# A change to a kernel

A Trainium2 kernel in raw Bass. Each change is traced through the code before it is run; then its result is given, and at the end why.

## The inputs

From the reference program:

~~~python
D_MODEL = 1024
BATCH = 1
SEQ = 512
DEPTH = 2
N_META = 16
NORM_EPS = 1e-6
SSM_D_INNER = 2 * D_MODEL
SSM_HEAD_DIM = 64
SSM_HEADS = SSM_D_INNER // SSM_HEAD_DIM
SSM_GROUPS = 4
SSM_HEADS_PER_GROUP = SSM_HEADS // SSM_GROUPS
SSM_STATE = 128
SSM_CONV = 4
SSM_CHUNK = 256
SSM_CONV_DIM = SSM_D_INNER + 2 * SSM_GROUPS * SSM_STATE
SSM_IN_DIM = SSM_D_INNER + SSM_CONV_DIM + SSM_HEADS
SB_HEAD_DIM = 64
SB_HEADS = D_MODEL // SB_HEAD_DIM
SB_WIDTH = SB_HEADS * SB_HEAD_DIM
SB_Q_BLOCK = 128
D_FF = 256 * ((8 * D_MODEL // 3 + 255) // 256)
FFN_CONV = 3
CHUNK = 64
LEFT_CHUNKS = 8
BAND = LEFT_CHUNKS + 1
ATTN_HEAD_DIM = 64
ATTN_HEADS = D_MODEL // ATTN_HEAD_DIM
MAX_REL = 256
DN_HEAD_DIM = 128
DN_HEADS = D_MODEL // DN_HEAD_DIM
DN_WIDTH = DN_HEADS * DN_HEAD_DIM
CONV_K = 4
D_FF_2 = 4 * D_MODEL
EPS = 1e-6
N_MIXERS = 2
N_ATTN_LAYERS = (DEPTH + 1) // 2
N_DN_LAYERS = DEPTH // 2
_drawn_inputs = setup_inputs
def setup_inputs(seed=0):
    out = dict(first_inputs(seed))
    for name, value in second_inputs(seed + 1).items():
        if name != "x":
            out[name + "_2"] = value
    return out
def setup_inputs(seed=0):
    import zlib
    import numpy as np
    out = dict(_drawn_inputs(seed))
    spreads = {}
    factors = {'kv_norm': 4.79,
     'sb_norm': 8.0,
     'ffn_norm': 2.884,
     'ffn_conv_b': 2.796,
     'attn_norm_2': 8.0,
     'attn_rel_bias_2': 4.111,
     'dn_norm_2': 3.619,
     'dn_head_norm_2': 6.276,
     'mlp_norm_2': 3.118,
     'final_norm_2': 2.872}
    for name, (base, spread) in spreads.items():
        noise = np.random.default_rng([zlib.crc32(name.encode()), seed]).standard_normal(out[name].shape)
        drawn = base * np.exp(spread * noise) if base else spread * noise
        out[name] = jnp.asarray(drawn.astype(out[name].dtype))
    for name, factor in factors.items():
        out[name] = (out[name] * factor).astype(out[name].dtype)
    return out
~~~

## The kernel

This version passes the check below. Parts that the changes do not touch are left out, as marked.

~~~python
from contextlib import ExitStack
import concourse.bass as bass
from concourse import mybir
F32 = mybir.dt.float32
F32R = mybir.dt.float32r
ACT = mybir.ActivationFunctionType
ALU = mybir.AluOpType
AX = mybir.AxisListType.X
P = 128
D = 1024
KT = D // P
META = 16
# ... lines 13 to 73 left out
def build_program(nc, slabs, params, x_in, rel_in, consts_in, out):
    ctx = ExitStack()
    with ctx:
# ... lines 77 to 161 left out
        def slab_lo(dve, s, i=0):
            n = s + AHEAD
            dve.wait_ge(S("w_hi"), n + 1 + 4 * i)
            dve.tensor_tensor(w_low[:, n % RING, :], w_raw[:, n % RING, :],
                              w_high[:, n % RING, :].bitcast(F32), ALU.subtract).then_inc(S("w_lo"), 1)
        def lows_begin(eng, name):
            eng.wait_ge(S("w_lo"), SLAB0[name] + AHEAD)
        def lows_pool(pool, name):
            lows_begin(pool, name)
            steps(pool, name, lambda j, i: slab_lo(pool, SLAB0[name] + j, i))
# ... lines 172 to 276 left out
        def residual_dve(dve, name, T, split=None, join=False):
            s0, kgs = SLAB0[name], KGS[name]
            for u in range(KT):
                for kg in range(kgs):
                    s = s0 + u * kgs + kg
                    if s + AHEAD < N_SLABS:
                        slab_lo(dve, s)
# ... lines 284 to 304 left out
        def residual_act(act, name, T, n=None, split=None, join=False, first=0):
            s0, kgs = SLAB0[name], KGS[name]
            for u in range(KT):
# ... lines 308 to 317 left out
                elif n == 9:
# ... lines 319 to 370 left out
        def ffn_dve(dve, layer, n, split):
# ... lines 372 to 375 left out
            for r, k in enumerate(FFN_ROUNDS):
# ... lines 377 to 384 left out
                def body(j, i):
# ... lines 386 to 388 left out
                    if r:
                        slab_lo(dve, SLAB0[name] + j, i)
# ... lines 391 to 435 left out
        def mlp_dve(dve, layer, n, split):
            stats_dve(dve, n)
            for r in range(MT // KT):
# ... lines 439 to 447 left out
                def body(j, i):
                    slab_lo(dve, SLAB0[name] + j, i)
# ... lines 450 to 497 left out
        def scaled_stage_dve(dve, name, dst, T, scale=None):
            def body(j, i):
                slab_lo(dve, SLAB0[name] + j, i)
# ... lines 501 to 784 left out
        def ssd_dve(dve):
            for kt in range(KT):
                split_lo(dve, 0, kt, "ssd_norm", LA)
                if kt == 3:
                    slab_lo(dve, 1 - AHEAD)
            dve.wait_ge(S("consts_loaded"), 16)
            stats_dve(dve, 0)
            slab_lo(dve, SLAB0["dt"])
# ... lines 793 to 880 left out
            for j in range(XT):
                slab_lo(dve, Z0 + j)
# ... lines 883 to 895 left out
            for hh in range(SSM_HEADS):
# ... lines 897 to 903 left out
                if hh >= FIRST_OUT:
                    if hh % 2 == 0:
                        slab_lo(dve, OUT_S + (hh - FIRST_OUT) // 2)
# ... lines 907 to 919 left out
            for w in range(SSM_HEADS - FIRST_OUT, 4 * KT):
                if w % 2 == 0:
                    slab_lo(dve, OUT_S + w // 2)
# ... lines 923 to 926 left out
                elif w == 21:
# ... lines 928 to 931 left out
                elif w == 22:
                    group_lo(last, 2)
                    group_lo(last, 3)
                elif w > 3 * KT:
# ... lines 936 to 1004 left out
        def sb_pe(pe):
            gemm(pe, "k", xh, xl, LA, ready=(S("x_lo"), 16), norm=2)
            def v_half(f, half, bank):
                s = SV + 2 * f
                if half == 0:
# ... lines 1010 to 1012 left out
                    elif f > 1:
# ... lines 1014 to 1202 left out
        def sb_dve(dve):
            stats_dve(dve, 2)
            for j in range(KT):
                slab_lo(dve, SLAB0["k"] + j)
# ... lines 1207 to 1264 left out
            slab_lo(dve, SV)
            slab_lo(dve, SV + 1)
            take_v(0, V_BANK[0])
            slab_lo(dve, SV + 2)
# ... lines 1269 to 1271 left out
            slab_lo(dve, SV + 3)
# ... lines 1273 to 1278 left out
            for hh in range(NH):
# ... lines 1280 to 1282 left out
                slab_lo(dve, SV + 4 + hh)
# ... lines 1284 to 1290 left out
                elif hh % 2:
# ... lines 1292 to 1295 left out
            for u in range(KT):
                if u % 2 == 0:
                    slab_lo(dve, SLAB0["sb_out1"] + u // 2)
# ... lines 1299 to 1389 left out
        def slabs_begun(hh):
            begun = []
            for q in range(3 * hh, 3 * hh + 3):
                if q % 2 == 0:
                    begun.append(SR + AHEAD_UNITS + q // 2 if q < SLOTS else SLAB0["rel_out0"] + (q - SLOTS) // 2)
            return begun
        def rel_pe(pe):
# ... lines 1397 to 1404 left out
            def v_transposes(f):
                pe.wait_ge(S("tile_taken"), TR0 + 3 * f + 2 + 3)
                for i in range(4):
                    mm = pe.transpose(ps[:, 3, P * i:P * i + P], v_row[:, P * i:P * i + P], ident[:])
                mm.then_inc(S("rel_vt"), 1)
            def scores(hh):
                f, po = hh // 2, 64 * (hh % 2)
                if hh % 2 == 0:
                    pe.wait_ge(S("tile_taken"), TR0 + 3 * f + 2 + 2)
                    pe.wait_ge(S("swapped"), 64 * (KT + f + 1))
                if hh:
                    pe.wait_ge(S("rel_biased"), 4 * hh)
                own, other = slice(po, po + 64), slice(64 - po, P - po)
                def block(i):
                    n, (bk, c) = P * (i + 1), S_AT[i]
                    if i in (1, 2):
                        q, k = rel_q[other, P * (i - 1):P * i], rel_k[other, 0:n]
                    else:
                        q, k = X[own, f, P * i:P * i + P], X[own, 8 + f, 0:n]
                    return pe.matmul(ps[:, bk, c:c + n], q, k, start=True, stop=True, skip_group_check=True)
                block(1).then_inc(S("block1"), 1)
                block(3).then_inc(S("rel_scores"), 1)
                block(2).then_inc(S("rel_scores_other"), 1)
                pe.wait_ge(S("block1"), 16 + hh + 1)
                block(0).then_inc(S("rel_scores"), 1)
            def transposes(hh):
                if hh:
                    pe.wait_ge(S("rel_ta"), hh)
                    pe.wait_ge(S("rel_tb"), hh)
                pe.wait_ge(S("rel_vt_taken"), hh // 2 + 1)
                pe.wait_ge(S("rel_prob"), hh + 1)
                for j in range(4):
                    bk, c = T_AT[j]
                    for i in range(j, 4):
                        mm = pe.transpose(ps[:, bk, c + P * (i - j):c + P * (i - j + 1)],
                                          prob[:, hh % 2, POFF[i] + P * j:POFF[i] + P * j + P], ident[:])
                mm.then_inc(S("rel_t"), 1)
            def values(p):
                if p:
                    pe.wait_ge(S("rel_o"), p)
                else:
                    pe.wait_ge(S("tile_taken"), TR0 + AHEAD_UNITS + 2)
                pe.wait_ge(S("rel_ta"), 2 * p + 2)
                pe.wait_ge(S("rel_tb"), 2 * p + 2)
                for j in range(4):
                    n = SEQ - P * j
                    for z in range(2):
                        hh = 2 * p + z
                        mm = pe.matmul(ps[64 * z:64 * z + 64, O_BANK, P * j:SEQ], B[:, j, 64 * hh:64 * hh + 64],
                                       probT[:, z, TOFF[j]:TOFF[j] + n], start=j == 0, stop=j == 3, skip_group_check=True)
                mm.then_inc(S("rel_values"), 1)
            def out_tile(r, u):
                s, t = SLAB0[f"rel_out{r}"] + u // 2, TILE0[f"rel_out{r}"] + u
                if u % 2 == 0:
                    pe.wait_ge(S("w_lo"), s + 1)
                if r == 0 and u == 5:
                    pe.wait_ge(S("rel_biased"), 4 * NH)
                pe.wait_ge(S("tile_taken"), t + (2 if r == 0 and u < 5 else 1))
                mm = blocks_pe(pe, s, out_bank(r, u), mh, ml, 4 * (u % 2), 4 * (u % 2) + 4, 4 * r, True, True, SEQ)
                mm.then_inc(S("slab_done") if u % 2 else S("rel_even"), 1)
            pe.wait_ge(S("w_lo"), SR + 1)
            pe.wait_ge(S("tile_taken"), TR0 + 2)
            for b in range(KT):
                pe.wait_ge(S("x_lo"), 40 + b + 1)
                mm = blocks_pe(pe, SR, X_BANK, xh, xl, b, b + 1, b, b == 0, b == KT - 1, SEQ)
            mm.then_inc(S("slab_done"), 1)
            join_pe(pe)
            for n in range(1, AHEAD_UNITS):
                for half in range(2):
                    unit(n, half)
                if n == 2:
                    scores(0)
                if n == 3:
                    v_transposes(0)
            for hh in range(NH):
                if hh + 1 < NH:
                    scores(hh + 1)
                for k in range(3):
                    q = 3 * hh + k
                    if q < SLOTS:
# ... lines 1485 to 1493 stand in the diff
            pe.wait_ge(S("rel_o"), NH // 2)
            for u in range(KT):
                out_tile(1, u)
        def rel_act(act):
            slab_hi(act, SR)
            join_act(act)
            for n in range(1, AHEAD_UNITS):
                slab_hi(act, SR + n)
            def exps(hh):
                act.wait_ge(S("rel_max"), hh + 1)
                for i in range(4):
                    v = prob[:, hh % 2, POFF[i]:POFF[i] + P * (i + 1)]
                    act.activation(v, v, ACT.Exp,
                                   bias=rmax[:, hh % 2, i:i + 1], accum_out=rsum[:, hh % 2, i:i + 1]).then_inc(S("rel_exp"), 1)
            def take_t(hh):
                act.wait_ge(S("rel_t"), hh + 1)
                if hh >= 2:
                    act.wait_ge(S("rel_values"), hh // 2)
                act.activation(probT[:, hh % 2, 0:512], ps[:, 3, :], ACT.Copy).then_inc(S("rel_ta"), 1)
            def out_hi(p):
                act.wait_ge(S("rel_values"), p + 1)
                act.activation(mh[:, p, 0:SEQ], ps[:, O_BANK, :], ACT.Copy).then_inc(S("rel_o_hi"), 1)
            exps(0)
            for hh in range(NH):
                begun = slabs_begun(hh)
# ... lines 1519 to 1527 stand in the diff
                if u % 2 == 0:
                    slab_hi(act, SLAB0["rel_out1"] + u // 2)
                split_hi(act, 6, 6, u, "mlp_norm_2", SEQ, 0)
                square(act, 6, u, SEQ)
        def rel_dve(dve):
            slab_lo(dve, SR)
            join_dve(dve)
            def take_unit(n):
                f, kind = n // 3, n % 3
                dve.wait_ge(S("slab_done"), SR + n + 1)
                src = ps[:, unit_bank(n), :]
                if kind == 0:
                    op = dve.tensor_tensor(X[:, 8 + f, 0:SEQ], src, rstd[:, 0:SEQ], ALU.mult)
                elif kind == 1:
                    op = dve.scalar_tensor_tensor(X[:, f, 0:SEQ], src, 0.125, rstd[:, 0:SEQ], ALU.mult, ALU.mult)
                else:
                    if f:
                        dve.wait_ge(S("rel_vt"), f)
                    op = dve.tensor_tensor(v_row[:], src, rstd[:, 0:SEQ], ALU.mult)
                op.then_inc(S("tile_taken"), 1)
            def take_vt(f):
                dve.wait_ge(S("rel_vt"), f + 1)
                dve.tensor_copy(B[:, 0:4, P * f:P * f + P], ps[:, 3, :].rearrange("p (a n) -> p a n", a=4))\
                   .then_inc(S("rel_vt_taken"), 1)
            def maxima(hh):
                dve.wait_ge(S("rel_bias"), 2 * hh + 2)
                if hh >= 2:
                    dve.wait_ge(S("rel_t"), hh - 1)
                for i in S_ORDER:
                    n, (bk, c) = P * (i + 1), S_AT[i]
                    if i == 2:
                        dve.wait_ge(S("rel_scores_other"), hh + 1)
                    else:
                        dve.wait_ge(S("rel_scores"), 2 * hh + (1 if i == 3 else 2))
                    dve.tensor_tensor_reduce(prob[:, hh % 2, POFF[i]:POFF[i] + n], ps[:, bk, c:c + n],
                                             rel_t[:, hh % 2, 384 - P * i:SEQ], 1.0, -BIG, ALU.add, ALU.max,
                                             rmax[:, hh % 2, i:i + 1]).then_inc(S("rel_biased"), 1)
                dve.wait_ge(S("rel_biased"), 4 * hh + 4)
                dve.tensor_scalar(rmax[:, hh % 2, :], rmax[:, hh % 2, :], -1.0, None, ALU.mult).then_inc(S("rel_max"), 1)
            def normalise(hh):
                r = rsum[:, hh % 2, :]
                dve.wait_ge(S("rel_exp"), 4 * hh + 4)
                dve.reciprocal(r, r).then_inc(S("rel_recip"), 1)
                dve.wait_ge(S("rel_recip"), hh + 1)
                for i in range(4):
                    v = prob[:, hh % 2, POFF[i]:POFF[i] + P * (i + 1)]
                    op = dve.tensor_scalar(v, v, r[:, i:i + 1], None, ALU.mult)
                op.then_inc(S("rel_prob"), 1)
            def take_t(hh):
                dve.wait_ge(S("rel_t"), hh + 1)
                if hh >= 2:
                    dve.wait_ge(S("rel_values"), hh // 2)
                for j in range(1, 4):
                    n, (bk, c) = SEQ - P * j, T_AT[j]
                    op = dve.tensor_copy(probT[:, hh % 2, TOFF[j]:TOFF[j] + n], ps[:, bk, c:c + n])
                op.then_inc(S("rel_tb"), 1)
            def out_lo(p):
                dve.wait_ge(S("rel_o_hi"), p + 1)
                dve.tensor_tensor(ml[:, p, 0:SEQ], ps[:, O_BANK, :], mh[:, p, 0:SEQ].bitcast(F32),
                                  ALU.subtract).then_inc(S("rel_o"), 1)
            def add_out(r, u):
                bank = out_bank(r, u)
                if u % 2:
                    dve.wait_ge(S("slab_done"), SLAB0[f"rel_out{r}"] + u // 2 + 1)
                else:
                    dve.wait_ge(S("rel_even"), 4 * r + u // 2 + 1)
                dve.wait_ge(S("x2_done"), u + 1)
                dve.tensor_tensor(hv(u, SEQ), ps[:, bank, :], hv(u, SEQ), ALU.add).then_inc(S("tile_taken"), 1)
            def take_slot(q):
                if q < SLOTS:
                    if q % 2:
                        take_unit(AHEAD_UNITS + q // 2)
                else:
                    add_out(0, q - SLOTS)
            for n in range(AHEAD_UNITS):
                if n:
                    slab_lo(dve, SR + n)
                take_unit(n)
                if n == 2:
                    maxima(0)
                if n:
                    for kt in ((0, 1, 2), (3, 4), (5, 6, 7))[n - 1]:
                        join_state(dve, kt)
            take_vt(0)
            for hh in range(NH):
                begun = slabs_begun(hh)
                if hh:
                    take_slot(3 * hh - 1)
                normalise(hh)
                if hh + 1 < NH:
# ... lines 1618 to 1627 stand in the diff
                        take_vt(hh // 2 + 1)
            take_slot(3 * NH - 1)
            for u in range(KT):
                if u % 2 == 0:
                    slab_lo(dve, SLAB0["rel_out1"] + u // 2)
                add_out(1, u)
                if u >= 1:
                    split_lo(dve, 6, u - 1, "mlp_norm_2", SEQ, 0)
            split_lo(dve, 6, KT - 1, "mlp_norm_2", SEQ, 0)
        def rel_pool(pool):
            for hh in range(NH):
                if hh >= 2:
                    pool.wait_ge(S("rel_biased"), 4 * (hh - 1))
                pool.dma_start(rel_t[:, hh % 2, :], rel_in[hh]).then_inc(S("rel_loaded"), 16)
                pool.wait_ge(S("rel_loaded"), 16 * (hh + 1))
                pool.memset(rel_t[0:64, hh % 2, 448:SEQ], -BIG).then_inc(S("rel_bias"), 2)
            stats_pool(pool, 6, SEQ)
        DH = 8
        CH = 4
        take = scratch("dn_", A0, A_SIZE)
        k_tok = take("k_tok", CH, D)
        big = [take(f"big{i}", CH, P) for i in range(8)]
        t1a = [sb(f"dn_t{i}", CH, P, at=at) for i, at in enumerate(
            [T1_AT, T1_AT + 2048, T2_AT, T2_AT + 2048, PAD_AT, PAD_AT + 2048, CACC_AT, CACC_AT + 2048])]
        take_c = scratch("dnc_", C0, C_SIZE)
        big += t1a + [take_c("c0", CH, P), take_c("c1", CH, P)]
        take_b = scratch("dnb_", B0 + 4 * D * 4, D * 4)
        state = [take_b(f"state{z}", P) for z in range(2)]
        vnew = [take_b(f"vnew{z}", P) for z in range(2)]
        resid = [take_b(f"resid{z}", P) for z in range(2)]
        gc_tok = take_b("gc_tok", CH, DH)
        be_tok = take_b("be_tok", CH, DH)
        nbe_tok = take_b("nbe_tok", CH, DH)
        glast = [take_b(f"glast{z}", CH) for z in range(2)]
        eglast = [take_b(f"eglast{z}", CH) for z in range(2)]
        kfac = [take_b(f"kfac{z}", CH) for z in range(2)]
        dneg = take_b("dneg", 1)
        KB, QG, BV, DM, LT, PM, XM, XTM, KD = range(9)
        buf = [big[0:9], big[9:18]]
        R8, RB = slice(0, DH), slice(32, 32 + DH)
        osq = [sqa, rstd]
        l2_buf = [sqa[:, 0:SEQ], t1[:, 0, 0:SEQ], t1[:, 1, 0:SEQ], t2[:, 0, 0:SEQ], t2[:, 1, 0:SEQ],
                  big[16][:].rearrange("p a b -> p (a b)"), big[17][:].rearrange("p a b -> p (a b)"),
                  cacc[:, 0, 0:SEQ], cacc[:, 1, 0:SEQ], pad[:, 0, 3:3 + SEQ]]
        NL2 = len(l2_buf)
        L2_AFTER = {0: (0, 1, 2), 1: (3,), 2: (4, 5, 6, 7), 3: (8, 9), 4: (10, 11, 12), 5: (13, 14, 15)}
        K_BANKS = ((1, 2), (4, 1), (6, 1), (1, 2))
        N_EARLY = 7
        def l2_tile(u):
            return (u + 8) % 16
        def l2_square(act, u):
            if u == 0:
                act.wait_ge(S("conv_used"), 2 + 24 + 16)
                act.wait_ge(S("stat_ready"), 7)
            act.activation(l2_buf[u], X[:, l2_tile(u), 0:SEQ], ACT.Square).then_inc(S("l2_sq"), 1)
        row_buf = [zd_t[R8, 3 + k, 0:SEQ] for k in range(5)]
        ab_t, g_rows = sqb, rvar
        def kc(hh, c):
            return X[:, 8 + hh, P * c:P * c + P]
        def half(t, q):
            return t[:, 2 * q:2 * q + 2, :].rearrange("p a b -> p (a b)")
        def bank_half(bank, q):
            return ps[:, bank + 2 * q, 2 * P * q:2 * P * q + 2 * P]
        def bcast4(m):
            return m.rearrange("p (o n) -> p o n", o=1).to_broadcast((P, CH, P))
        def dn_pe(pe):
            gemm(pe, "ab", xh, xl, SEQ, ready=(S("x_lo"), KT * 7), norm=7)
            for name in ("dn_qk", "dn_v"):
                gemm(pe, name, xh, xl, SEQ)
            def to_tokens(src, i, bank, step):
                for f in range(KT):
                    mm = pe.transpose(ps[:, bank + step * (f // 4), P * (f % 4):P * (f % 4 + 1)], src(f)[:, P * i:P * i + P], ident[:])
                mm.then_inc(S("vtok_ready"), 1)
            def after_z(j):
                for u in L2_AFTER.get(j, ()):
                    pe.wait_ge(S("l2_sq"), u + 1)
                    if u >= 4:
                        pe.wait_ge(S("l2_ln"), u - 3)
                    pe.matmul(ps[:, 4 + u % 4, :], ones[:, 0:P], l2_buf[u % NL2], start=True, stop=True).then_inc(S("l2_sum"), 1)
                if 1 <= j <= 4:
# ... lines 1708 to 1712 left out
                elif j == 5:
# ... lines 1714 to 1721 left out
                elif j == 6:
# ... lines 1723 to 1725 left out
                elif j == 7:
# ... lines 1727 to 1741 left out
            for pr in range(DH // 2):
                both = [(z, 2 * pr + z, 4 * z, buf[z]) for z in range(2)]
                for z, hh, b0, w in both:
                    if pr:
                        pe.wait_ge(S("dn_vnew"), 8 * (pr - 1) + 6 + z + 1)
                    elif z:
# ... lines 1748 to 1824 left out
        def dn_act(act):
# ... lines 1826 to 1845 left out
            for j in range(KT):
# ... lines 1847 to 1853 left out
                elif j in (2, 3, 5, 6):
# ... lines 1855 to 1888 left out
            for pr in range(DH // 2):
# ... lines 1890 to 1910 left out
                for k in range(1, 7):
# ... lines 1912 to 1923 left out
                    elif k in (4, 5):
# ... lines 1925 to 1938 left out
        def dn_dve(dve):
# ... lines 1940 to 1942 left out
            slab_lo(dve, SLAB0["ab"])
# ... lines 1944 to 1970 left out
            for j in range(KT):
# ... lines 1972 to 1976 left out
                slab_lo(dve, SLAB0["dn_z"] + j)
# ... lines 1978 to 1987 left out
                elif j == 6:
# ... lines 1989 to 2012 left out
            for pr in range(DH // 2):
# ... lines 2014 to 2045 left out
                for k in range(1, 7):
# ... lines 2047 to 2058 left out
                    elif k in (3, 4) and pr:
                        norm_out(2 * pr - 5 + k)
                    elif k == 5 and pr:
# ... lines 2062 to 2087 left out
        def dn_pool(pool):
            lows_pool(pool, "dn_qk")
            lows_begin(pool, "dn_v")
            for j in range(2):
                slab_lo(pool, SLAB0["dn_v"] + j)
            for j in range(2, KT):
                slab_lo(pool, SLAB0["dn_v"] + j)
# ... lines 2095 to 2226 left out
        def _(dve):
# ... lines 2228 to 2230 left out
            slab_lo(dve, -AHEAD)
# ... lines 2232 to 2329 left out
~~~

## The check

Each version is built for the chip and then run in the instruction-level simulator with its race detector on. The run must end, and the outputs must be finite and agree with the reference within bounds. A version can fail by a data race, a semaphore race, a deadlock, NaN or inf, wrong values, a read of memory that it has not written, or a refusal by the build. The simulator fills memory that was never written with NaN and refuses most reads of bytes that still belong to an earlier tile. The race detector takes semaphore waits and drains, with what follows from them, as order. Queue order serves between TensorE's matmuls and transposes, except in the row-tile case below; on another engine it does not order a compute instruction's write after an earlier compute instruction's read, whatever the distance. It also counts as data races, when nothing orders them, two engines on one PSUM bank and 32-partition quadrant, reads included; two matmuls from different row tiles of one tiling mode into one bank and quadrant; and two Pool instructions in which different Q7 cores both read or both write the same 16 partitions, the cores being counted from each operand's start partition. A wait on an engine's compute instruction covers its earlier compute instructions. Most reads of SBUF or PSUM bytes last written under another tensor's name are refused, padding included.

## Change 1, to the kernel above

~~~diff
--- before.py
+++ after.py
@@ -1485,9 +1485,9 @@
                         unit(AHEAD_UNITS + q // 2, q % 2)
                     else:
                         out_tile(0, q - SLOTS)
-                    if k == 0:
+                    if k == (hh + 1) % 2:
                         transposes(hh)
-                    elif k == 1 and hh % 2:
+                    if k == 1 and hh % 2:
                         values(hh // 2)
                         if hh + 1 < NH:
                             v_transposes(hh // 2 + 1)
@@ -1519,9 +1519,9 @@
                 slab_hi(act, begun[0])
                 if hh + 1 < NH:
                     exps(hh + 1)
-                take_t(hh)
                 if len(begun) > 1:
                     slab_hi(act, begun[1])
+                take_t(hh)
                 if hh % 2:
                     out_hi(hh // 2)
             for u in range(KT):
@@ -1618,10 +1618,10 @@
                     maxima(hh + 1)
                 slab_lo(dve, begun[0])
                 take_slot(3 * hh)
+                if hh % 2 == 0:
+                    slab_lo(dve, begun[1])
+                    take_slot(3 * hh + 1)
                 take_t(hh)
-                if len(begun) > 1:
-                    slab_lo(dve, begun[1])
-                take_slot(3 * hh + 1)
                 if hh % 2:
                     out_lo(hh // 2)
                     if hh + 1 < NH:
~~~

### Trace

1. The hunks.
   - PE, `rel_pe` head loop: `transposes(hh)` moves to k = 1 for even hh and stays at k = 0 for odd hh. The `elif` before `values` becomes `if`. Touched: bank 3 and the `T_AT` banks, `rel_t`, `rel_values`.
   - ACT, `rel_act`: `take_t(hh)` moves behind `slab_hi(act, begun[1])`. Touched: `probT`, `rel_ta`, the weight ring.
   - DVE, `rel_dve`: for even hh, `slab_lo(begun[1])` and `take_slot(3*hh+1)` move ahead of `take_t`. For odd hh, `take_slot(3*hh+1)` is no longer issued. Touched: `tile_taken`, `rel_tb`, `hv`.

2. PE by hand. At hh = 0: slot 0, slot 1, `transposes(0)`, slot 2. At hh = 1: slot 3, `transposes(1)`, slot 4, `values(0)`, `v_transposes(1)`. Could `values` precede the transposes it needs? For odd hh, k = (1+1)%2 = 0 comes before k = 1, and `values(p)` still waits `rel_ta` and `rel_tb` ≥ 2p+2. Each hh issues `transposes` exactly once, so `rel_t` still reaches hh+1. Closed.

3. Does the later transpose for even hh form a cycle with DVE? At hh = 0, DVE now runs `take_slot(0)` (nothing), `slab_lo(begun[1])`, `take_slot(1)`, then `take_t(0)`. `take_slot(1)` is `take_unit(4)`, which waits `slab_done` from PE's slot 1. That slot now stands ahead of `transposes(0)`, so DVE asks for it in the order PE supplies it. The body of `unit` is left out. On the printed waits there is no cycle.

4. Is `begun[1]` always present for even hh? At hh = 0, q runs 0, 1, 2 and the even ones are 0 and 2, giving two entries. At hh = 1, q runs 3, 4, 5 and only 4 is even, giving one. The index is legal, and each slab gets one `slab_lo`, as before.

5. ACT: `slab_hi(begun[1])` ahead of `take_t`. DVE's `slab_lo(begun[1])` waits `w_hi` before its own `take_t`, so the earlier `slab_hi` serves the new DVE order. Had ACT kept `take_t` first, it would have waited on `rel_t` behind PE's slot 3hh+1. The body of `slab_hi` is left out. `take_t` keeps its waits on `rel_t` and `rel_values`. No fault is shown.

6. What did the dropped `take_slot(3*hh+1)` do for odd hh? There q = 3hh+1 is even, and `if q < SLOTS: if q%2:` does nothing for an even q. Above SLOTS the branch is `add_out(0, q - SLOTS)`. So is any such q ≥ SLOTS?
   - NH is 16, from 1024/64. AHEAD_UNITS is 4, as three join tuples serve n = 1..3.
   - There are 24 units (8 × 3), leaving 20 of two slots each, so SLOTS = 40. That agrees with 3·NH = 48 slots, whose last eight are the KT = 8 tiles of round 0.
   - hh = 1..11 odd give q = 4..34: nothing lost. hh = 13 gives q = 40, so `add_out(0, 0)` is lost. hh = 15 gives q = 46, so `add_out(0, 6)` is lost.
   
   No other printed call covers 40 or 46: `take_slot(3*hh-1)` at hh = 14 is 41, `take_slot(3*hh)` is 39, 42 and 45, even hh = 14 adds 43, and the tail is 47.

7. Consequence for `tile_taken`. Each `add_out` ends `.then_inc(S("tile_taken"), 1)`. The base before unit 0 is TR0+2: `values(0)` waits TR0+AHEAD_UNITS+2 after four units, and `v_transposes(f)` waits TR0+3f+5 after 3f+3 units. After 24 units the count is TR0+26.
   - `TILE0` is left out. With tiles numbered on from the units, t for u = 0 is TR0+24, and `out_tile(0,0)` waits t+2 = TR0+26, which is met.
   - `out_tile(0,1)`, slot 41 at hh = 13, k = 2, waits TR0+27. Only `add_out(0,0)` would supply it.
   - DVE goes on to hh = 14 and first calls `take_slot(41)`, that is `add_out(0,1)`. This waits `slab_done` ≥ SLAB0["rel_out0"]+1, and that increment comes from `out_tile(0,1)`, u odd.
   
   PE waits for DVE and DVE for PE: a cycle.

8. Could the stall be escaped if the numbering differed by one? Tile 6 is lost as well, and the later thresholds, such as `out_tile(1,u)` at t+1, count on every add. Without a stall, h tiles 0 and 6 would lack their round-0 sum. No printed line restores either count.

9. Forecast. Steps 2 to 5 show no earlier failure in what is printed; the unseen bank map of `unit_bank` leaves a small chance of a race first. The certain fault is the lost `add_out(0,0)` at hh = 13, which leaves PE on `tile_taken` and DVE on `slab_done` for ever. Wrong values rank below it, since the run should not reach an output. A deadlock is expected.

Verdict before the run: it deadlocks (chance of passing: 2 in 100).

### Result

The version deadlocked.

~~~text
DeadlockException: Deadlock detected!
simulate(): machine quiescent with 50 timeline(s) still parked — deadlock:
  core 0 I-1332: parked on SemWait { wait: SyncWait { sync_type: semaphore, id: 120, ant_name: Some("squares"), wait_mode: sem_ge_imm, wait_value: Some(42), wait_reg: None }, receive_overhead_ns: 35 }
  core 0 I-21255: parked on SemWait { wait: SyncWait { sync_type: semaphore, id: 111, ant_name: Some("tile_taken"), wait_mode: sem_ge_imm, wait_value: Some(284), wait_reg: None }, receive_overhead_ns: 29 }
~~~

## Trying a fix

Steps 6 and 7 found it: `add_out(0, 0)` and `add_out(0, 6)` are lost. The wait for `tile_taken` at 284 is likely step 7's `out_tile(0, 1)`; `squares` at 42 likely follows from it. Odd `hh` needs `take_slot(3 * hh + 1)` back, after `take_t`, matching PE's order.

~~~diff
--- before.py
+++ after.py
@@ -1624,4 +1624,5 @@
                 take_t(hh)
                 if hh % 2:
+                    take_slot(3 * hh + 1)
                     out_lo(hh // 2)
                     if hh + 1 < NH:
~~~

Slots 40 and 46 are taken again, so each slot has one `take_slot` and `tile_taken` gets its full count. For odd `hh` the DVE order is that of the passing kernel, and it follows PE: transposes, slot, values. The even-head reordering stays and had run up to the stall. What remains is head 14, where `out_tile(0, 3)` now precedes `transposes(14)`; the left-out `out_bank` map could hide a race there, but a small one. Chance of passing: 88 in 100.

The patched version passed the check.

The run confirms that restoring slots 40 and 46 ends the deadlock, and that the race feared at head 14 does not show in the check; the patched version was not run on a chip. The patch cures the fault: both adds to `hv` are made again. It gives up no reordering, only the dropping of the odd heads' call. That the two waits belong to `out_tile(0, 1)` and its followers stays a likely reading.

## Why change 1 failed

The rule comes from the code: a wait needs an increment that is not itself behind that wait. Before the change, `take_slot(3 * hh + 1)` stood outside any parity test, so every slot that PE filled was also taken. The Trainium skill's hang guide lists unsatisfiable waits as a cause, so a chip would hang too (not run).

The trace in hindsight. The forecast of a deadlock was right. Step 6 decided it, by following the dropped call to the last odd heads instead of stopping at the small ones where it does nothing; step 7 turned it into the cycle.

Step 7 rested on an assumed `TILE0` numbering, as it said; 284 agrees with it only if TR0 is 257, which is not printed. Steps 3 and 5 rested on the unseen bodies of `unit` and `slab_hi`, and step 9 left the `unit_bank` map open. The patched version keeps those reorderings, so the check found no fault in them.

To carry over. When a per-iteration call is moved under a parity condition, evaluate its argument for the skipped parity up to the last trips: a call that does nothing early may carry a semaphore increment once its index passes a threshold such as `SLOTS`.
